# Early expert-row gathers given their own buffers per phase, with new pacing for gate loads, routing parts and weight splits

A Trainium2 kernel in Tile, reviewed for correctness before it was run.

## The reference

~~~python
import math
import jax, jax.numpy as jnp
from jax import lax
import numpy as np
D_MODEL = 1024
BATCH = 1
SEQ = 512
DEPTH = 1
CHUNK = 64
MIX_A_WIDTH = D_MODEL // 2
MIX_B_WIDTH = D_MODEL - MIX_A_WIDTH
A_GROUPS = 8
A_GROUP_DIM = MIX_A_WIDTH // A_GROUPS
A_BLOCK = 128
B_HEADS = 8
B_HEAD_DIM = MIX_B_WIDTH // B_HEADS
B_LEFT_CHUNKS = 8
B_BAND = (B_LEFT_CHUNKS + 1) * CHUNK
REL_CLIP = 128
PEER_HEADS = 8
PEER_NKEYS = 128
PEER_EXPERTS = PEER_NKEYS * PEER_NKEYS
PEER_QDIM = 256
PEER_HALF = PEER_QDIM // 2
PEER_TOPK = 16
PEER_TOKEN_BLOCK = 128
IN_COLS = 2 * MIX_A_WIDTH + 3 * MIX_B_WIDTH
EPS = 1e-6
NEG_INF = -1e30
kernel_name = "hybrid_gmlp_chunkattn_peer_block"
def rms_norm(x, g):
    xf = x.astype(jnp.float32)
    y = xf * lax.rsqrt(jnp.mean(xf * xf, axis=-1, keepdims=True) + EPS)
    return (y * g.astype(jnp.float32)).astype(x.dtype)
def gmlp_spatial_gating(u, v, norm_g, w_s, b_s):
    bsz, s, _ = u.shape
    u = jax.nn.gelu(u)
    v = rms_norm(jax.nn.gelu(v), norm_g)
    nblk = s // A_BLOCK
    v = v.reshape(bsz, nblk, A_BLOCK, A_GROUPS, A_GROUP_DIM)
    pos = jnp.arange(A_BLOCK)
    mask = (pos[None, :] // CHUNK) <= (pos[:, None] // CHUNK)
    w = jnp.where(mask[None], w_s, jnp.zeros_like(w_s)).astype(v.dtype)
    sp = jnp.einsum('gij,bnjgc->bnigc', w, v) + b_s.T.astype(v.dtype)[None, None, :, :, None]
    return u * sp.reshape(bsz, s, MIX_A_WIDTH)
def banded_chunk_attention(q, k, v, q_g, k_g, rel_bias):
    bsz, s, _ = q.shape
    nc = s // CHUNK
    pad = B_LEFT_CHUNKS * CHUNK
    q = rms_norm(q.reshape(bsz, nc, CHUNK, B_HEADS, B_HEAD_DIM), q_g)
    k = rms_norm(k.reshape(bsz, s, B_HEADS, B_HEAD_DIM), k_g)
    v = v.reshape(bsz, s, B_HEADS, B_HEAD_DIM)
    padw = ((0, 0), (pad, 0), (0, 0), (0, 0))
    kp = jnp.pad(k, padw).reshape(bsz, nc + B_LEFT_CHUNKS, CHUNK, B_HEADS, B_HEAD_DIM)
    vp = jnp.pad(v, padw).reshape(bsz, nc + B_LEFT_CHUNKS, CHUNK, B_HEADS, B_HEAD_DIM)
    band_idx = jnp.arange(nc)[:, None] + jnp.arange(B_LEFT_CHUNKS + 1)[None, :]
    kb = kp[:, band_idx].reshape(bsz, nc, B_BAND, B_HEADS, B_HEAD_DIM)
    vb = vp[:, band_idx].reshape(bsz, nc, B_BAND, B_HEADS, B_HEAD_DIM)
    scores = jnp.einsum('bcihd,bcjhd->bhcij', q, kb).astype(jnp.float32) * (B_HEAD_DIM ** -0.5)
    qi = jnp.arange(CHUNK)[:, None] + pad
    kj = jnp.arange(B_BAND)[None, :]
    rel_idx = jnp.clip(qi - kj, -REL_CLIP, REL_CLIP) + REL_CLIP
    bias = rel_bias.astype(jnp.float32)[:, rel_idx]
    valid = kj >= (pad - jnp.arange(nc)[:, None] * CHUNK)
    scores = scores + bias[None, :, None]
    scores = jnp.where(valid[None, None, :, None, :], scores, NEG_INF)
    p = jax.nn.softmax(scores, axis=-1).astype(v.dtype)
    out = jnp.einsum('bhcij,bcjhd->bcihd', p, vb)
    return out.reshape(bsz, s, MIX_B_WIDTH)
def peer_ffn(x, w_query, sub_keys, expert_u, expert_v):
    bsz, s, d = x.shape
    tokens = x.reshape(-1, PEER_TOKEN_BLOCK, d)
    def block(xb):
        q = (xb @ w_query).reshape(PEER_TOKEN_BLOCK, PEER_HEADS, 2, PEER_HALF)
        sc = jnp.einsum('thpd,hpkd->thpk', q, sub_keys).astype(jnp.float32)
        s_top, i_top = lax.top_k(sc, PEER_TOPK)
        cand = s_top[:, :, 0, :, None] + s_top[:, :, 1, None, :]
        cand_idx = i_top[:, :, 0, :, None] * PEER_NKEYS + i_top[:, :, 1, None, :]
        cand = cand.reshape(PEER_TOKEN_BLOCK, PEER_HEADS, PEER_TOPK * PEER_TOPK)
        cand_idx = cand_idx.reshape(PEER_TOKEN_BLOCK, PEER_HEADS, PEER_TOPK * PEER_TOPK)
        best, pos = lax.top_k(cand, PEER_TOPK)
        eidx = jnp.take_along_axis(cand_idx, pos, axis=-1)
        g = jax.nn.softmax(best, axis=-1)
        u = jnp.take(expert_u, eidx, axis=0)
        h = jax.nn.gelu(jnp.einsum('thkd,td->thk', u, xb))
        vv = jnp.take(expert_v, eidx, axis=0)
        return jnp.einsum('thk,thkd->td', (g * h.astype(jnp.float32)).astype(xb.dtype), vv)
    return lax.map(block, tokens).reshape(bsz, s, d)
def setup_inputs(seed: int = 0) -> dict:
    key = jax.random.key(seed)
    ks = jax.random.split(key, 16)
    f32 = jnp.float32
    nrm = lambda k, shape, sc: jax.random.normal(k, shape, f32) * sc
    return {
        "x": nrm(ks[0], (BATCH, SEQ, D_MODEL), 1.0),
        "ln_mix_g": 1.0 + nrm(ks[1], (DEPTH, D_MODEL), 0.02),
        "w_in": nrm(ks[2], (DEPTH, D_MODEL, IN_COLS), D_MODEL ** -0.5),
        "gmlp_norm_g": 1.0 + nrm(ks[3], (DEPTH, MIX_A_WIDTH), 0.02),
        "gmlp_w_s": nrm(ks[4], (DEPTH, A_GROUPS, A_BLOCK, A_BLOCK), A_BLOCK ** -0.5),
        "gmlp_b_s": 1.0 + nrm(ks[5], (DEPTH, A_GROUPS, A_BLOCK), 0.1),
        "q_norm_g": 1.0 + nrm(ks[6], (DEPTH, B_HEAD_DIM), 0.02),
        "k_norm_g": 1.0 + nrm(ks[7], (DEPTH, B_HEAD_DIM), 0.02),
        "rel_bias": nrm(ks[8], (DEPTH, B_HEADS, 2 * REL_CLIP + 1), 0.1),
        "w_out": nrm(ks[9], (DEPTH, D_MODEL, D_MODEL), D_MODEL ** -0.5),
        "ln_ffn_g": 1.0 + nrm(ks[10], (DEPTH, D_MODEL), 0.02),
        "peer_w_query": nrm(ks[11], (DEPTH, D_MODEL, PEER_HEADS * PEER_QDIM), D_MODEL ** -0.5),
        "peer_sub_keys": nrm(ks[12], (DEPTH, PEER_HEADS, 2, PEER_NKEYS, PEER_HALF), PEER_HALF ** -0.5),
        "peer_u": nrm(ks[13], (DEPTH, PEER_EXPERTS, D_MODEL), D_MODEL ** -0.5),
        "peer_v": nrm(ks[14], (DEPTH, PEER_EXPERTS, D_MODEL), 0.1),
    }
def reference(x, ln_mix_g, w_in, gmlp_norm_g, gmlp_w_s, gmlp_b_s, q_norm_g, k_norm_g, rel_bias,
              w_out, ln_ffn_g, peer_w_query, peer_sub_keys, peer_u, peer_v):
    a0, a1 = MIX_A_WIDTH, 2 * MIX_A_WIDTH
    q0, k0, v0 = a1, a1 + MIX_B_WIDTH, a1 + 2 * MIX_B_WIDTH
    for l in range(DEPTH):
        xn = rms_norm(x, ln_mix_g[l])
        proj = xn @ w_in[l]
        a_out = gmlp_spatial_gating(proj[..., :a0], proj[..., a0:a1],
                                    gmlp_norm_g[l], gmlp_w_s[l], gmlp_b_s[l])
        b_out = banded_chunk_attention(proj[..., q0:k0], proj[..., k0:v0], proj[..., v0:],
                                       q_norm_g[l], k_norm_g[l], rel_bias[l])
        x = x + jnp.concatenate([a_out, b_out], axis=-1) @ w_out[l]
        x = x + peer_ffn(rms_norm(x, ln_ffn_g[l]), peer_w_query[l], peer_sub_keys[l],
                         peer_u[l], peer_v[l])
    return x
_drawn_inputs = setup_inputs
def setup_inputs(seed=0):
    import zlib
    import numpy as np
    out = dict(_drawn_inputs(seed))
    spreads = {}
    factors = {'ln_mix_g': 3.742,
     'gmlp_norm_g': 23.152,
     'q_norm_g': 8.0,
     'k_norm_g': 8.0,
     'rel_bias': 23.138,
     'ln_ffn_g': 64.0,
     'gmlp_b_s': 3.573}
    for name, (base, spread) in spreads.items():
        noise = np.random.default_rng([zlib.crc32(name.encode()), seed]).standard_normal(out[name].shape)
        drawn = base * np.exp(spread * noise) if base else spread * noise
        out[name] = __import__('jax').numpy.asarray(drawn.astype(out[name].dtype))
    for name, factor in factors.items():
        out[name] = (out[name] * factor).astype(out[name].dtype)
    return out
~~~

## The kernel before

This version passed the check below.

Parts that the change does not touch are left out, as marked.

~~~python
import itertools
from contextlib import ExitStack
import concourse.bass as bass
import concourse.tile as tile
from concourse import mybir
from concourse.masks import make_identity
F32 = mybir.dt.float32
F32R = mybir.dt.float32r
BF16 = mybir.dt.bfloat16
I32 = mybir.dt.int32
U32 = mybir.dt.uint32
AF = mybir.ActivationFunctionType
ALU = mybir.AluOpType
AX = mybir.AxisListType
PSUM = bass.MemoryType.PSUM
DRAM = bass.MemoryType.DRAM
P = 128
D = 1024
S = 512
TT = S // P
KT = D // P
WA = 512
HB = 8
NH = 8
TOPK = 16
NK = 128
CH = 256
CW = 512
EPS = 1e-6
LOW = -3.0e38
NPAIR = [TOPK // (i + 1) for i in range(TOPK)]
NCAND = sum(NPAIR)
POFF = [sum(NPAIR[:i]) for i in range(TOPK)]
ROWS = [(i, NPAIR.index(n) + NPAIR.count(n)) for i, n in enumerate(NPAIR) if NPAIR.index(n) == i]
GT = 1
UX = 64
ND = TT - GT
T0 = GT * P
NDT = ND * P
NDU = NDT - UX
HS = NH * TOPK // 2
NB = 128
BC = 2
NCHK = NB // BC
ORDER = [*range(GT, TT), *range(GT)]
LAG = 3
RAW = 3
HI = 5
LO = 5
ROW = 4
ROWE = 4
LAGE = 3
BRIDGE = 8
EARLY = 3
LEAD = 2
ON_ACT = 2
AHEAD = 23
LAST = 3
SOME = 14
FILL = 1
DELAY = 6
SLACK = 4
PRIO = 400
PARTS = 4
ROUTE = 5
GB = 8
TC = 8
TG = 16
NG = NDT // TG
def bcast_rows(ap, n):
    return bass.AP(tensor=ap.tensor, offset=ap.offset, ap=[[0, P], [1, n]])
def hybrid_block(tc, x, ln1, w_in, gng, wsT, bsb, qkg, bias, w_out, ln2, wq, skT, uT, ud, vd, out):
    nc = tc.nc
    ctx = ExitStack()
    with ctx:
        const = ctx.enter_context(tc.tile_pool(name="const", bufs=1))
        wst = ctx.enter_context(tc.tile_pool(name="wst", bufs=2))
        ps_u = ctx.enter_context(tc.tile_pool(name="ps_u", bufs=2, space=PSUM))
        psa_ctx = ExitStack()
        ps_a = psa_ctx.enter_context(tc.tile_pool(name="ps_a", bufs=6, space=PSUM))
        dram = ctx.enter_context(tc.tile_pool(name="dram", bufs=1, space=DRAM))
        def pu():
            return ps_u.tile([P, 512], F32, name="pu", tag="pu")
        def pa():
            return ps_a.tile([P, 512], F32, name="pa", tag="pa")
        def big(tag, dt, bufs):
            return wst.tile([P, 1024], dt, name=tag, tag=tag, bufs=bufs)
        ident = const.tile([P, P], F32, name="ident")
        make_identity(nc, ident)
        iota_k = const.tile([P, P], F32, name="iota_k")
        nc.gpsimd.iota(iota_k, pattern=[[1, P]], base=0, channel_multiplier=0,
                       allow_small_or_imprecise_dtypes=True)
        loads = []
        def load_split(src, eng=nc.vector, **dims):
            raw = big("raw", F32, RAW)
            hi = big("hi", F32R, HI)
            lo = big("lo", F32R, LO)
            fold = (lambda v: v.rearrange("p (a b) -> p a b", **dims)) if dims else (lambda v: v)
            load = nc.sync.dma_start(fold(raw), src)
            loads[:] = [getattr(load, "ins", load)]
            nc.scalar.activation(hi, raw, AF.Copy)
            eng.tensor_tensor(lo, raw, hi.bitcast(F32), op=ALU.subtract)
            return fold(hi), fold(lo)
        def chunk_of(w, c, ch=CH, eng=nc.vector):
            n = 1024 // ch
            parts = [load_split(w[j * n * P:(j + 1) * n * P, c * ch:(c + 1) * ch]
                                .rearrange("(k p) n -> p k n", p=P), eng, b=ch) for j in range(KT // n)]
            def at(k, cols=slice(0, ch)):
                return tuple(v[:, k % n, cols] for v in parts[k // n])
# ... lines 110 to 114 left out
        def rms_scale(pool, ss, n, w):
            r = pool.tile([P, w], F32, name="rstd", tag=f"rstd{w}", bufs=2)
# ... lines 117 to 120 left out
        def norm_transposed(pool, tiles, gain, hi, lo, ts_=range(TT)):
            xs = {}
            for t in ts_:
                ss = pool.tile([P, 1], F32, name="ss", tag="ss", bufs=4)
                junk = pool.tile([P, D], BF16, name="junk", tag="junk", bufs=2)
                nc.scalar.activation(junk, tiles[t], AF.Square, accum_out=ss)
                r = rms_scale(pool, ss, D, 1)
                xt = pool.tile([P, D], F32, name="xs", tag="xs", bufs=4)
# ... lines 129 to 141 left out
        out_r = out.rearrange("(t p) d -> t p d", p=P)
        xn_ctx = ExitStack()
        xn = xn_ctx.enter_context(tc.tile_pool(name="xn", bufs=1))
        xh = xn.tile([P, KT, S], F32R, name="xh", tag="xh", bufs=1)
        xl = xn.tile([P, KT, S], F32R, name="xl", tag="xl", bufs=1)
        xm_ctx = ExitStack()
        xm = xm_ctx.enter_context(tc.tile_pool(name="xm", bufs=1))
        mh = xm.tile([P, KT, S], F32R, name="mh")
        ml = xm.tile([P, KT, S], F32R, name="ml")
        pre_ctx = ExitStack()
        pre = pre_ctx.enter_context(tc.tile_pool(name="pre", bufs=1))
        qkT = pre.tile([P, 8, S], F32, name="qkT")
        v_sb = [pre.tile([P, WA], F32, name=f"v_sb{t}") for t in range(TT)]
        vn = [pre.tile([P, WA], F32, name=f"vn{t}") for t in range(TT)]
        ugT = pre.tile([P, 4, S], F32, name="ugT")
        def token_major(lh, ll, w, evac, by_tile=False):
            if by_tile:
# ... lines 159 to 164 left out
                return
            pss = [pa() if t < 3 else pu() for t in range(TT)]
            for k in range(KT):
                for t in range(TT):
# ... lines 169 to 172 left out
        with tc.tile_pool(name="prea", bufs=1) as prea:
            warm = prea.tile([P, 1], F32, name="warm")
            nc.vector.memset(warm, 1.0)
            nc.scalar.activation(warm, warm, AF.Sqrt)
            g1 = prea.tile([P, D], F32, name="g1")
            x_t = []
            for t in range(TT):
                xt = prea.tile([P, D], F32, name="x_t", tag="xq", bufs=4)
                if t == 0:
                    nc.sync.dma_start(xt[:, 0:512], x_r[t][:, 0:512])
                    nc.scalar.dma_start(xt[:, 512:D], x_r[t][:, 512:D])
                    nc.sync.dma_start(g1, bcast_rows(ln1, D))
                else:
                    nc.sync.dma_start(xt, x_r[t])
                x_t.append(xt)
                if t == 0:
                    w0 = chunk_of(w_in, 2 * WA // CW, CW)
            qkgt = const.tile([P, 2], F32, name="qkgt")
            nc.sync.dma_start(qkgt, qkg)
            nc.vector.tensor_scalar(qkgt[:, 0:1], qkgt[:, 0:1], 0.125, None, op0=ALU.mult)
            norm_transposed(prea, x_t, g1, xh, xl)
            qk = [prea.tile([P, D], F32, name="qk", tag="xq", bufs=4) for t in range(TT)]
# ... lines 195 to 198 left out
            for t in range(TT):
                sq = prea.tile([P, D], F32, name="sq", tag="xs", bufs=4)
                nc.scalar.activation(sq, qk[t], AF.Square)
                ss = prea.tile([P, 16], F32, name="ssh", tag="ssh", bufs=2)
                nc.vector.reduce_sum(ss, sq.rearrange("p (h d) -> p h d", d=64), axis=AX.X)
                r = rms_scale(prea, ss, 64, 16)
                qn = prea.tile([P, D], F32, name="qn", tag="xs", bufs=4)
# ... lines 206 to 221 left out
        with tc.tile_pool(name="preb", bufs=1) as preb:
            wst_t = preb.tile([P, 8, P], F32, name="wst_t")
            nc.sync.dma_start(wst_t, wsT)
            nc.gpsimd.memset(wst_t[64:128, :, 0:64], 0.0)
            bst = preb.tile([P, 4, P], F32, name="bst")
            nc.sync.dma_start(bst, bsb)
            gngt = preb.tile([P, WA], F32, name="gngt")
            nc.gpsimd.dma_start(gngt, bcast_rows(gng, WA))
            def rows_of(h):
                return slice((h % 2) * 64, (h % 2) * 64 + 64)
            bts, sts, pes, pTs, pvs = [], {}, {}, {}, {}
            for h in range(HB):
                bt = preb.tile([P, S], F32, name=f"bt{h}")
                nc.sync.dma_start(bt, bias[h])
                nc.gpsimd.memset(bt[0:64, 448:512], -1.0e30)
                bts.append(bt)
            def scores(t, hs):
                if hs[0] == 0:
                    sts[t] = preb.tile([P, 2, HB], F32, name="st", tag="st", bufs=2)
                nk = (t + 1) * P
                pss = []
                for h in hs:
                    rows = rows_of(h)
                    ps = pa()
                    nc.tensor.matmul(ps[:, :nk], qkT[rows, h // 2, t * P:(t + 1) * P],
# ... lines 247 to 250 left out
            def weights(t, h, ps):
                st = sts[t]
                nk = (t + 1) * P
                sc = preb.tile([P, S], F32, name="sc", tag="sc", bufs=2)
                nc.vector.tensor_tensor_reduce(sc[:, :nk], ps[:, :nk], bts[h][:, S - nk:], -1.0, -LOW,
                                               op0=ALU.add, op1=ALU.min, accum_out=st[:, 0, h:h + 1])
                pe = preb.tile([P, S], F32, name="pe", tag="pe", bufs=2 * LAG + 1)
# ... lines 258 to 262 left out
            def transposed(t, h):
# ... lines 264 to 268 left out
                pT = preb.tile([P, S], F32, name="pT", tag="pT", bufs=3)
                nc.scalar.copy(pT[:, :nk], pt[:, :nk])
                pTs[t, h] = pT
            def values(t, hs):
# ... lines 273 to 277 left out
                for j in range(t + 1):
                    for h, pT in zip(hs, pTh):
                        nc.tensor.matmul(pv[rows_of(h), pair], v_sb[j][:, h * 64:(h + 1) * 64],
                                         pT[:, j * P:(j + 1) * P], start=j == 0, stop=j == t)
            def mixed(t):
# ... lines 283 to 286 left out
            def gate_values():
# ... lines 288 to 291 left out
                for t in range(TT):
                    ss = preb.tile([P, 1], F32, name="ss", tag="ss", bufs=4)
                    junk = preb.tile([P, WA], BF16, name="junk", tag="junk", bufs=2)
# ... lines 295 to 329 left out
            with tc.manual_schedule(engines={mybir.EngineType.PE}):
                for i in range(len(steps) + LAG + 3):
                    if i < len(steps):
                        scores(*steps[i])
                    next(fill, None)
                    if i == len(steps) - 1:
                        gated_values()
                    if 0 <= i - LAG < len(steps):
                        t, hs = steps[i - LAG]
                        for h in hs:
                            transposed(t, h)
                    if 0 <= i - LAG - 1 < len(steps):
                        t, hs = steps[i - LAG - 1]
                        values(t, hs)
                    if 0 <= i - LAG - 2 < len(steps) and steps[i - LAG - 2][1][1] == HB - 1:
                        mixed(steps[i - LAG - 2][0])
                for _ in fill:
                    pass
        pre_ctx.close()
        xbp = ctx.enter_context(tc.tile_pool(name="xbp", bufs=1, side="right"))
        xch = xbp.tile([P, KT, NDU], F32R, name="xch")
        xcl = xbp.tile([P, KT, NDU], F32R, name="xcl")
        xbh = xn.tile([P, KT, S], F32R, name="xbh", tag="xh", bufs=1)
        xbl = xn.tile([P, KT, S], F32R, name="xbl", tag="xl", bufs=1)
        x2d = dram.tile([TT, P, D], F32, name="x2d")
        xbd = dram.tile([2, P, D], F32, name="xbd")
        with tc.tile_pool(name="prec", bufs=1) as preb:
            g2row = preb.tile([P, D], F32, name="g2row")
            nc.gpsimd.dma_start(g2row, bcast_rows(ln2, D))
            x2 = []
            for t in range(TT):
                xt = preb.tile([P, D], F32, name="x2", tag="x2", bufs=TT)
                nc.sync.dma_start(xt, x_r[t])
                x2.append(xt)
            def residual(c):
# ... lines 365 to 368 left out
            for t in ORDER:
                nc.sync.dma_start(x2d[t], x2[t])
            with tc.high_priority(offset=PRIO):
                xs = norm_transposed(preb, x2, g2row, xbh, xbl, ORDER)
            nc.sync.dma_start(xbd[0], xs[0])
            nc.sync.dma_start(xbd[1], xs[TT - 1])
        xm_ctx.close()
        psa_ctx.close()
        ps_x = ctx.enter_context(tc.tile_pool(name="ps_x", bufs=1, space=PSUM))
        ps_a = ctx.enter_context(tc.tile_pool(name="ps_b", bufs=4, space=PSUM))
        def px():
            return ps_x.tile([P, D], F32, name="px", tag="px")
        rt = ctx.enter_context(tc.tile_pool(name="rt", bufs=1, side="right"))
        eidx = rt.tile([P, TT, NH * TOPK], F32, name="eidx")
        gate = rt.tile([P, TT, NH * TOPK], F32, name="gate")
        eint = rt.tile([P, NH * TOPK], I32, name="eint")
        hw = rt.tile([P, NH * TOPK], F32, name="hw")
        actp = ctx.enter_context(tc.tile_pool(name="actp", bufs=1, side="right"))
        acts = {}
        gat_ctx = ExitStack()
        gat = gat_ctx.enter_context(tc.tile_pool(name="gat", bufs=1, side="right"))
        xbu = px()
        row = gat.tile([P, D], F32, name="rowe", tag="rowe", bufs=ROWE)
        for i in range(P // UX):
            nc.sync.dma_start(row[i * UX:(i + 1) * UX, :], xbd[1, P - UX:, :])
        nc.scalar.copy(xbu[:, 0:512], row[:, 0:512])
        nc.scalar.copy(xbu[:, 512:], row[:, 512:])
        eu = gat.tile([P, HS], F32, name="eu")
        eui = gat.tile([P, HS], I32, name="eui")
        du = gat.tile([P, HS], F32, name="du")
        dots = gat.tile([P, NH // 2, 2, TOPK], F32, name="dots")
        early, issued = [], []
        def gather_early(n):
            for j in early[:n]:
                row = gat.tile([P, D], F32, name="rowe", tag="rowe", bufs=ROWE)
                nc.gpsimd.indirect_dma_start(out=row, out_offset=None, in_=ud,
                                             in_offset=bass.IndirectOffsetOnAxis(ap=eui[:, j:j + 1], axis=0))
                issued.append((j, row))
            del early[:n]
        def dots_early(lag):
            while len(issued) > lag:
                j, row = issued.pop(0)
                nc.vector.scalar_tensor_tensor(row, row, 1.0, xbu, op0=ALU.mult, op1=ALU.mult,
                                               accum_out=du[:, j:j + 1])
        def indices_early(h):
            js = slice(h // 2 * TOPK, (h // 2 + 1) * TOPK)
            nc.gpsimd.dma_start(eu[0:P - UX, js], eidx[P - UX:P, TT - 1, (h + 1) * TOPK:(h + 2) * TOPK])
            nc.scalar.copy(eu[P - UX:P, js], eidx[P - UX:P, TT - 1, h * TOPK:(h + 1) * TOPK])
        def ready_early(h):
            js = slice(h // 2 * TOPK, (h // 2 + 1) * TOPK)
            nc.scalar.copy(eui[:, js], eu[:, js])
            early.extend(range(js.start, js.stop))
        def weights_early(part):
            own = slice(P - UX, P)
            d = du.rearrange("p (a k) -> p a k", k=TOPK)
            if part == 0:
                nc.vector.tensor_copy(dots[own, :, 0, :], d[own])
                nc.gpsimd.dma_start(dots[own, :, 1, :], d[0:P - UX])
            else:
                nc.scalar.activation(dots[own], dots[own], AF.Gelu_apprx_tanh)
                nc.vector.tensor_tensor(gate[own, TT - 1, :], gate[own, TT - 1, :],
                                        dots[own].rearrange("p a b k -> p (a b k)"), op=ALU.mult)
        ready, begun, more = [], [], []
        def split_tile(i, eng):
            c, b = divmod(i, BC)
            if b == 0:
                slot = c % (AHEAD + 1)
                acts[c] = (actp if slot < SOME else more[0]).tile([P, BC, NDU], F32, name="act", tag=f"act{slot}")
            ready.append((c, b, load_split(uT[i], eng, b=P)))
        def multiply_tile(whole=False):
            c, b, (hi, lo) = ready.pop(0)
            ps = pu()
            for k in range(KT):
                x2 = (xbh[:, k, T0:T0 + NDU], xbl[:, k, T0:T0 + NDU]) if whole else (xch[:, k, :], xcl[:, k, :])
                mm3(ps[:, :NDU], (hi[:, k, :], lo[:, k, :]), x2, k == 0, k == KT - 1)
            begun.append((c, b, ps))
        def activate_tile():
            c, b, ps = begun.pop(0)
            nc.scalar.activation(acts[c][:, b, :], ps[:, :NDU], AF.Gelu_apprx_tanh)
        def first_products(i, n, eng=nc.vector, whole=False):
            for j in range(i, i + n):
                split_tile(j, eng)
                multiply_tile(whole)
                activate_tile()
                yield
        bits = rt.tile([P, 6], U32, name="bits")
        for i in range(6):
            nc.vector.memset(bits[:, i:i + 1], 1 << i)
        routing = ExitStack()
        rq = routing.enter_context(tc.tile_pool(name="rq", bufs=1))
        s0d = dram.tile([NH, P, 2 * NK], F32, name="s0d")
        def top16(val, pos, src, scratch):
            nc.vector.max(val[:, 0:8], src)
            nc.vector.max_index(pos[:, 0:8], val[:, 0:8], src)
            nc.vector.match_replace(scratch, val[:, 0:8], src, LOW)
            nc.vector.max(val[:, 8:16], scratch)
            nc.vector.max_index(pos[:, 8:16], val[:, 8:16], scratch)
        def keys(pool, n):
            return (pool.tile([P, 2, n, 2, TOPK], F32, name="top", tag="top", bufs=2),
                    pool.tile([P, n, 2, TOPK], U32, name="pos", tag="pos", bufs=2))
        def best_keys(pool, top, pos, u, p2, src):
            rep = pool.tile([P, NK], F32, name="rep", tag="rep", bufs=2)
            top16(top[:, 0, u, p2, :], pos[:, u, p2, :], src, rep)
        def pairs(pool, top, pos, n):
            nc.scalar.activation(top[:, 1, :, 0, :], pos[:, :, 0, :], AF.Copy, scale=float(NK))
            nc.scalar.copy(top[:, 1, :, 1, :], pos[:, :, 1, :])
            cand = pool.tile([P, 2, n, NCAND], F32, name="cand", tag="cand", bufs=2)
            a = top.rearrange("p a t q r -> p (a t) q r")
            c = cand.rearrange("p a t n -> p (a t) n")
# ... lines 478 to 484 left out
        def choose(pool, cand, n, best, to, mask, tree):
            nc.gpsimd.tensor_copy(tree, cand[:, 1, :, None, 0:32].to_broadcast([P, n, TOPK, 32]))
            bpos = pool.tile([P, n, TOPK], U32, name="bpos", tag="bpos", bufs=2)
            for t in range(n):
                rep = pool.tile([P, NCAND], F32, name="rep2", tag="rep2", bufs=2)
# ... lines 490 to 495 left out
            for i in reversed(range(6)):
                if i == 5:
                    m = NCAND - 32
                    other = cand[:, 1, :, None, 32:NCAND].to_broadcast([P, n, TOPK, m])
                else:
                    m = 1 << i
                    other = tree[:, :, :, m:2 * m]
# ... lines 503 to 505 left out
        def softmax(pool, best, n):
            full = [P, n, TOPK]
            ex = pool.tile(full, F32, name="ex")
            nc.vector.tensor_tensor(ex, best, best[:, :, 0:1].to_broadcast(full), op=ALU.subtract)
            nc.scalar.activation(ex, ex, AF.Exp)
            zs = pool.tile([P, n], F32, name="zs")
# ... lines 512 to 514 left out
        def candidates(h):
            w = chunk_of(wq, h, eng=nc.gpsimd)
            skt = rq.tile([P, 2, NK], F32, name="skt", tag="skt", bufs=2)
            nc.sync.dma_start(skt, skT[:, 2 * h:2 * h + 2, :])
            top, pos = keys(rq, ND)
            qts = []
            for p2 in range(2):
# ... lines 522 to 525 left out
                qt = rq.tile([P, S], F32, name="qt", tag="qt", bufs=2)
                nc.scalar.copy(qt, ps)
                qts.append(qt)
            fill = first_products((len(acts)) * BC, FILL * BC, nc.gpsimd, True)
            next(fill, None)
            s0 = rq.tile([P, 2, NK], F32, name="s0", tag="s0", bufs=2)
            for p2 in range(2):
                sp = pa()
                for t in range(TT):
                    nc.tensor.matmul(sp[:, t * P:(t + 1) * P], qts[p2][:, t * P:(t + 1) * P],
                                     skt[:, p2, :], start=True, stop=True)
                sc = rq.tile([P, ND, NK], F32, name="scr", tag="scr", bufs=2)
                nc.scalar.copy(sc, sp.rearrange("p (t n) -> p t n", n=NK)[:, GT:, :])
                nc.scalar.copy(s0[:, p2, :], sp[:, 0:NK])
                for t in range(ND):
                    best_keys(rq, top, pos, t, p2, sc[:, t, :])
            nc.scalar.dma_start(s0d[h], s0.rearrange("p a n -> p (a n)"))
            for _ in fill:
                pass
            return pairs(rq, top, pos, ND)
        for _ in first_products(0, BC, nc.vector, True):
            pass
        cands = []
        for h in range(NH + 1):
            if h > 2 and h % 2 == 1:
                ready_early(h - 3)
            dots_early(0)
            gather_early(EARLY)
            if h < NH:
                cands.append(candidates(h))
            else:
                for _ in first_products(len(acts) * BC, BRIDGE, nc.gpsimd, True):
                    pass
            if h > 0:
                hs = slice((h - 1) * TOPK, h * TOPK)
                mask = pa()[:, 0:6 * ND * TOPK].bitcast(U32)
                tree = rq.tile([P, ND, TOPK, 32], F32, name="tree", tag="tree", bufs=1)
                choose(rq, cands.pop(0), ND, gate[:, GT:, hs], eidx[:, GT:, hs], mask, tree)
                if h % 2 == 0:
                    indices_early(h - 2)
            if h == 4:
                nc.gpsimd.tensor_copy(xch, xbh[:, :, T0:T0 + NDU])
                nc.gpsimd.tensor_copy(xcl, xbl[:, :, T0:T0 + NDU])
        softmax(rq, gate[:, GT:, :].rearrange("p t (h k) -> p (t h) k", k=TOPK), ND * NH)
        ready_early(NH - 2)
        routing.close()
        xn_ctx.close()
        gd = dram.tile([NB // GB, P, NG, GB * TG], F32, name="gd")
        more.append(ctx.enter_context(tc.tile_pool(name="more", bufs=1)))
        gp_ctx = ExitStack()
        gp = gp_ctx.enter_context(tc.tile_pool(name="gp", bufs=1))
        def indices_of(t):
            ei = gp.tile([P, NH * TOPK], I32, name="ei", tag="ei", bufs=1)
            ii = gp.tile([P, 2, NH * TOPK], I32, name="ii", tag="ii", bufs=1)
            ff = gp.tile([P, 2, NH * TOPK], F32, name="ff", tag="ff", bufs=2)
            nc.scalar.copy(ei, eidx[:, t, :])
            nc.vector.tensor_scalar(ii[:, 0, :], ei, 7, None, op0=ALU.logical_shift_right)
            nc.vector.tensor_scalar(ii[:, 1, :], ei, NK - 1, None, op0=ALU.bitwise_and)
            nc.scalar.copy(ff, ii)
            return ff
        def gates_of(t, ff):
            ps = pa()
            nc.tensor.transpose(ps[:, 0:P], ff[:, 0, :], ident)
            nc.tensor.transpose(ps[:, P:2 * P], ff[:, 1, :], ident)
            nc.tensor.transpose(ps[:, 2 * P:3 * P], gate[:, t, :], ident)
            it = ps[:, 0:2 * P].rearrange("p (a t) -> p a t", a=2)
            gt = gp.tile([P, P], F32, name="gt", tag="gt", bufs=2)
            nc.scalar.copy(gt, ps[:, 2 * P:3 * P])
            ni = gp.tile([P, P], F32, name="ni", tag="ni", bufs=2)
            nc.scalar.activation(ni, ps[:, 0:P], AF.Copy, scale=-1.0)
            return it, ni, gt
        def second_one_hot(g, c):
# ... lines 598 to 600 left out
            bm = gp.tile([P, TC, P], F32, name="bm", tag="bm", bufs=LEAD + 1)
            nc.vector.tensor_tensor(bm, iota_k[:, None, :].to_broadcast(full),
                                    it[:, 1, ts_, None].to_broadcast(full), op=ALU.is_equal)
            nc.gpsimd.tensor_tensor(bm, bm, gt[:, ts_, None].to_broadcast(full), op=ALU.mult)
            return bm
        def first_one_hot(g, c):
# ... lines 607 to 609 left out
            am = gp.tile([P, TC, P], F32, name="am", tag="am", bufs=LEAD + 1)
# ... lines 611 to 617 left out
        def products(am, bm, c, st):
            for q in range(TC // 4):
# ... lines 620 to 623 left out
                t0 = (c * TC + 4 * q) % TG
                nc.scalar.copy(st[:, :, t0:t0 + 4], ps.rearrange("p (t b) -> p b t", b=NB))
        def store(n, st):
            nc.scalar.dma_start(gd[:, :, n, :].rearrange("q p f -> p q f"),
                                st.rearrange("p (q b) t -> p q (b t)", b=GB))
        def rows_of_v(c):
            return [load_split(vd.rearrange("(a b) d -> a b d", b=NB)[:, c * BC + b, :]) for b in range(BC)]
        steps = NDT // TC
        per = P // TC
        weights, bms, ams, gs, ff = {}, {}, {}, {}, {}
        i0 = len(acts) * BC
        split = i0
        def split_next(eng=nc.gpsimd):
            nonlocal split
            if split < AHEAD * BC:
                split_tile(split, eng)
                split += 1
        engines = {getattr(mybir.EngineType, e) for e in ("PE", "DVE", "Activation", "Pool")}
        own = steps - UX // TC
        with tc.manual_schedule(engines=engines):
            ff[0] = indices_of(GT)
            split_next()
            gs[0] = gates_of(GT, ff.pop(0))
            split_next()
            for n in range(steps + LEAD):
                t, c = divmod(n, per)
                if n < steps:
                    bms[n] = second_one_hot(gs[t], c)
                if n >= LEAD:
                    m = n - LEAD
                    if m * TC % TG == 0:
                        st = gp.tile([P, NB, TG], F32, name="gst", tag="gst", bufs=2)
                    products(ams.pop(m), bms.pop(m), m % per, st)
                    if (m + 1) * TC % TG == 0:
                        store(m * TC // TG, st)
                while begun:
                    activate_tile()
                if n < steps:
                    ams[n] = first_one_hot(gs[t], c)
                if n < own - 7:
                    gather_early(n % 2 + 1 if len(early) > own - 7 - n else 1)
                dots_early(LAGE)
                if t + 1 < ND:
                    if c == per - 5:
                        ff[t + 1] = indices_of(GT + t + 1)
                    if c == per - 2:
                        gs[t + 1] = gates_of(GT + t + 1, ff[t + 1])
                if n == own - 7:
                    assert not early
                    dots_early(0)
                    weights_early(0)
                if n == own - 5:
                    weights_early(1)
                if n == own - 1:
                    gs[t] = gates_of(GT + t, ff.pop(t))
                here = LEAD + (AHEAD * BC - i0 - LAST * BC - LEAD) * (n + 1) // steps
                while split - len(ready) - i0 < min(here, AHEAD * BC - i0 - LAST * BC):
                    multiply_tile()
                    split_next(nc.vector if split % 2 else nc.gpsimd)
            while ready:
                if split == AHEAD * BC and not weights:
                    weights[0] = rows_of_v(0)
                multiply_tile()
                split_next(nc.vector)
                if len(begun) > 1:
                    activate_tile()
            while begun:
# ... lines 691 to 693 left out
        ep = ctx.enter_context(tc.tile_pool(name="ep", bufs=1))
        xb0 = ep.tile([P, D], F32, name="xb0")
        nc.gpsimd.dma_start(xb0, xbd[0])
        acc0 = ep.tile([P, D], F32, name="acc0")
        nc.gpsimd.dma_start(acc0, x2d[0])
        def route_gathered(b):
            n = NH // PARTS
            sc = ep.tile([P, n, 2, NK], F32, name="sc0", tag="sc0", bufs=1)
            (nc.sync if b else nc.gpsimd).dma_start(sc.rearrange("p h a n -> p h (a n)"), s0d[b * n:(b + 1) * n].rearrange("h p a -> p h a"))
            top, pos = keys(ep, n)
            for h in range(n):
# ... lines 705 to 708 left out
            mask = ep.tile([P, 6 * n * TOPK], U32, name="mask", tag="mask", bufs=1)
            tree = ep.tile([P, D], F32, name="tree", tag="row", bufs=ROW)
# ... lines 711 to 714 left out
        def gather_u(j):
            row = ep.tile([P, D], F32, name="row", tag="row", bufs=ROW)
            nc.gpsimd.indirect_dma_start(out=row, out_offset=None, in_=ud,
                                         in_offset=bass.IndirectOffsetOnAxis(ap=eint[:, j:j + 1], axis=0))
            nc.vector.scalar_tensor_tensor(row, row, 1.0, xb0, op0=ALU.mult, op1=ALU.mult,
                                           accum_out=hw[:, j:j + 1])
            if j % TOPK == TOPK - 1:
# ... lines 722 to 724 left out
        def gather_v(j):
            row = ep.tile([P, D], F32, name="row", tag="row", bufs=ROW)
            nc.gpsimd.indirect_dma_start(out=row, out_offset=None, in_=vd,
                                         in_offset=bass.IndirectOffsetOnAxis(ap=eint[:, j:j + 1], axis=0))
            nc.vector.scalar_tensor_tensor(acc0, row, hw[:, j:j + 1], acc0, op0=ALU.mult, op1=ALU.add)
        gathers = []
        for h in range(NH + 1):
# ... lines 732 to 736 left out
        def gather_some(n):
            for _ in range(min(n, len(gathers))):
                f, j = gathers.pop(0)
                f(j)
        acx = px()
        accs = [[acx[:, 0:512], acx[:, 512:]]] + [[pa() for _ in range(2)] for _ in range(ND - 1)]
        gcs = {}
        def load_gates(q, eng):
            gcs[q] = ep.tile([P, NG, GB, TG], F32, name="gc", tag="gc", bufs=2)
            eng.dma_start(gcs[q].rearrange("p n b t -> p (n b t)"), gd[q].rearrange("p n f -> p (n f)"))
        def second_product(c):
            w = weights.pop(c) if c in weights else rows_of_v(c)
            if c == 0:
                load_gates(0, nc.gpsimd)
            gc = gcs[c * BC // GB]
            act = acts.pop(c)
            wh = ep.tile([P, BC, NDT], F32R, name="wh", tag="wh", bufs=2)
            wl = ep.tile([P, BC, NDT], F32R, name="wl", tag="wl", bufs=2)
            for b in range(BC):
                bb = (c * BC + b) % GB
                av = act[:, b, :].rearrange("p (n t) -> p n t", t=TG)
                nc.vector.tensor_tensor(av, av, gc[:, 0:NDU // TG, bb, :], op=ALU.mult)
            nc.scalar.activation(wh[:, :, 0:NDU], act, AF.Copy)
            mark = nc.vector.tensor_tensor(wl[:, :, 0:NDU], act, wh[:, :, 0:NDU].bitcast(F32), op=ALU.subtract)
            if c * BC % GB == BC and c * BC + GB < NB:
                with tc.issue_after(loads[-1]):
                    load_gates(c * BC // GB + 1, nc.sync)
            b0 = (c * BC) % GB
            gu = gc[:, NDU // TG:, b0:b0 + BC, :]
            hu, lu = (w_[:, :, NDU:].rearrange("p b (n t) -> p n b t", t=TG) for w_ in (wh, wl))
            nc.scalar.activation(hu, gu, AF.Copy)
            nc.vector.tensor_tensor(lu, gu, hu.bitcast(F32), op=ALU.subtract)
            order = [(b, t) for b in range(BC) for t in range(ND)]
            if c == NCHK - 1:
                order.sort(key=lambda bt: bt[1])
            for b, t in order:
                first = c == 0 and b == 0
                last = c == NCHK - 1 and b == BC - 1
                tok = slice(t * P, (t + 1) * P)
                for half in range(2):
                    ds_ = slice(half * 512, (half + 1) * 512)
                    nc.tensor.matmul(accs[t][half], wh[:, b, tok], w[b][0][:, ds_], start=first, stop=False)
                    nc.tensor.matmul(accs[t][half], wh[:, b, tok], w[b][1][:, ds_], start=False, stop=False)
                for half in range(2):
                    ds_ = slice(half * 512, (half + 1) * 512)
                    nc.tensor.matmul(accs[t][half], wl[:, b, tok], w[b][0][:, ds_], start=False, stop=last)
            return mark
        total = len(gathers)
        weight = 2 * NCHK - AHEAD
        with tc.manual_schedule(engines={mybir.EngineType.PE}):
            for c in range(NCHK):
                with tc.high_priority(offset=PRIO):
                    mark = second_product(c)
                    if c + AHEAD < NCHK:
                        for b in range(BC):
                            eng = nc.gpsimd if c < PARTS * ROUTE and b == 0 else nc.vector
                            for _ in first_products((c + AHEAD) * BC + b, 1, eng):
                                pass
                if c % ROUTE == 0 and c < PARTS * ROUTE:
                    route_gathered(c // ROUTE)
                passed = c + 1 + min(c + 1, NCHK - AHEAD)
                with tc.issue_after(mark.ins if hasattr(mark, "ins") else mark):
                    gather_some(min(total, total * max(0, passed - DELAY) // (weight - SLACK - DELAY))
                                - (total - len(gathers)))
            gather_some(len(gathers))
        nc.sync.dma_start(out_r[0], acc0)
        for t in range(ND):
            res = ep.tile([P, D], F32, name="res", tag="row", bufs=ROW)
            nc.sync.dma_start(res, x2d[GT + t])
            for half in range(2):
                ds_ = slice(half * 512, (half + 1) * 512)
                nc.vector.tensor_tensor(res[:, ds_], res[:, ds_], accs[t][half], op=ALU.add)
            nc.sync.dma_start(out_r[GT + t], res)
def layouts(inputs):
    import numpy as np
    f = {k: np.asarray(v) for k, v in inputs.items()}
    diff = np.arange(P)[:, None] + 384 - np.arange(S)[None, :]
    rel = np.clip(diff, -128, 128) + 128
    a = {
# ... lines 816 to 822 left out
        "qkg": np.stack([np.tile(f["q_norm_g"][0], 2), np.tile(f["k_norm_g"][0], 2)], axis=1),
# ... lines 824 to 827 left out
        "skT": f["peer_sub_keys"][0].transpose(3, 0, 1, 2).reshape(P, 2 * NH, NK),
        "uT": f["peer_u"][0].reshape(P, NB, KT, P).transpose(1, 3, 2, 0).reshape(NB, P, KT * P),
        "ud": f["peer_u"][0],
        "vd": f["peer_v"][0],
    }
    return {k: np.ascontiguousarray(v) for k, v in a.items()}
def kernel(**inputs):
# ... lines 835 to 838 left out
    for name, a in layouts(inputs).items():
        arrays[f"in_{name}"] = a
        args.append(nc.dram_tensor(f"in_{name}", a.shape, mybir.dt.from_np(a.dtype), kind="ExternalInput").ap())
    args.append(nc.dram_tensor("out_0", (S, D), F32, kind="ExternalOutput").ap())
# ... lines 843 to 847 left out
~~~

## The change

The change gathers more of the early expert rows while the routing phase runs, using eight row buffers in the routing pool, so that the one-hot phase needs only one gather per step from four buffers in its own pool. All early dot products of the routing phase are drained before that pool closes. In the second-product loop, the gate blocks are prefetched one chunk earlier, the routing parts are spaced six chunks apart, and all weight splits move to the vector engine.

~~~diff
--- before.py
+++ after.py
@@ -47,12 +47,13 @@
 RAW = 3
 HI = 5
 LO = 5
 ROW = 4
+ROWA = 8
 ROWE = 4
 LAGE = 3
 BRIDGE = 8
-EARLY = 3
+EARLY = 6
 LEAD = 2
 ON_ACT = 2
 AHEAD = 23
 LAST = 3
@@ -61,9 +62,9 @@
 DELAY = 6
 SLACK = 4
 PRIO = 400
 PARTS = 4
-ROUTE = 5
+ROUTE = 6
 GB = 8
 TC = 8
 TG = 16
 NG = NDT // TG
@@ -387,9 +388,11 @@
         acts = {}
         gat_ctx = ExitStack()
         gat = gat_ctx.enter_context(tc.tile_pool(name="gat", bufs=1, side="right"))
         xbu = px()
-        row = gat.tile([P, D], F32, name="rowe", tag="rowe", bufs=ROWE)
+        routing = ExitStack()
+        rq = routing.enter_context(tc.tile_pool(name="rq", bufs=1))
+        row = rq.tile([P, D], F32, name="rowe", tag="rowe", bufs=ROWA)
         for i in range(P // UX):
             nc.sync.dma_start(row[i * UX:(i + 1) * UX, :], xbd[1, P - UX:, :])
         nc.scalar.copy(xbu[:, 0:512], row[:, 0:512])
         nc.scalar.copy(xbu[:, 512:], row[:, 512:])
@@ -397,11 +400,11 @@
         eui = gat.tile([P, HS], I32, name="eui")
         du = gat.tile([P, HS], F32, name="du")
         dots = gat.tile([P, NH // 2, 2, TOPK], F32, name="dots")
         early, issued = [], []
-        def gather_early(n):
+        def gather_early(n, rows_of, n_rows):
             for j in early[:n]:
-                row = gat.tile([P, D], F32, name="rowe", tag="rowe", bufs=ROWE)
+                row = rows_of.tile([P, D], F32, name="rowe", tag="rowe", bufs=n_rows)
                 nc.gpsimd.indirect_dma_start(out=row, out_offset=None, in_=ud,
                                              in_offset=bass.IndirectOffsetOnAxis(ap=eui[:, j:j + 1], axis=0))
                 issued.append((j, row))
             del early[:n]
@@ -453,10 +456,8 @@
                 yield
         bits = rt.tile([P, 6], U32, name="bits")
         for i in range(6):
             nc.vector.memset(bits[:, i:i + 1], 1 << i)
-        routing = ExitStack()
-        rq = routing.enter_context(tc.tile_pool(name="rq", bufs=1))
         s0d = dram.tile([NH, P, 2 * NK], F32, name="s0d")
         def top16(val, pos, src, scratch):
             nc.vector.max(val[:, 0:8], src)
             nc.vector.max_index(pos[:, 0:8], val[:, 0:8], src)
@@ -549,9 +550,9 @@
         for h in range(NH + 1):
             if h > 2 and h % 2 == 1:
                 ready_early(h - 3)
             dots_early(0)
-            gather_early(EARLY)
+            gather_early(EARLY, rq, ROWA)
             if h < NH:
                 cands.append(candidates(h))
             else:
                 for _ in first_products(len(acts) * BC, BRIDGE, nc.gpsimd, True):
@@ -567,8 +568,9 @@
                 nc.gpsimd.tensor_copy(xch, xbh[:, :, T0:T0 + NDU])
                 nc.gpsimd.tensor_copy(xcl, xbl[:, :, T0:T0 + NDU])
         softmax(rq, gate[:, GT:, :].rearrange("p t (h k) -> p (t h) k", k=TOPK), ND * NH)
         ready_early(NH - 2)
+        dots_early(0)
         routing.close()
         xn_ctx.close()
         gd = dram.tile([NB // GB, P, NG, GB * TG], F32, name="gd")
         more.append(ctx.enter_context(tc.tile_pool(name="more", bufs=1)))
@@ -660,9 +662,9 @@
                     activate_tile()
                 if n < steps:
                     ams[n] = first_one_hot(gs[t], c)
                 if n < own - 7:
-                    gather_early(n % 2 + 1 if len(early) > own - 7 - n else 1)
+                    gather_early(1, gp, ROWE)
                 dots_early(LAGE)
                 if t + 1 < ND:
                     if c == per - 5:
                         ff[t + 1] = indices_of(GT + t + 1)
@@ -757,11 +759,13 @@
                 av = act[:, b, :].rearrange("p (n t) -> p n t", t=TG)
                 nc.vector.tensor_tensor(av, av, gc[:, 0:NDU // TG, bb, :], op=ALU.mult)
             nc.scalar.activation(wh[:, :, 0:NDU], act, AF.Copy)
             mark = nc.vector.tensor_tensor(wl[:, :, 0:NDU], act, wh[:, :, 0:NDU].bitcast(F32), op=ALU.subtract)
-            if c * BC % GB == BC and c * BC + GB < NB:
+            if c == 1:
                 with tc.issue_after(loads[-1]):
-                    load_gates(c * BC // GB + 1, nc.sync)
+                    load_gates(1, nc.sync)
+            elif c * BC % GB == 0 and 0 < c * BC < NB - GB:
+                load_gates(c * BC // GB + 1, nc.sync)
             b0 = (c * BC) % GB
             gu = gc[:, NDU // TG:, b0:b0 + BC, :]
             hu, lu = (w_[:, :, NDU:].rearrange("p b (n t) -> p n b t", t=TG) for w_ in (wh, wl))
             nc.scalar.activation(hu, gu, AF.Copy)
@@ -787,12 +791,10 @@
             for c in range(NCHK):
                 with tc.high_priority(offset=PRIO):
                     mark = second_product(c)
                     if c + AHEAD < NCHK:
-                        for b in range(BC):
-                            eng = nc.gpsimd if c < PARTS * ROUTE and b == 0 else nc.vector
-                            for _ in first_products((c + AHEAD) * BC + b, 1, eng):
-                                pass
+                        for _ in first_products((c + AHEAD) * BC, BC):
+                            pass
                 if c % ROUTE == 0 and c < PARTS * ROUTE:
                     route_gathered(c // ROUTE)
                 passed = c + 1 + min(c + 1, NCHK - AHEAD)
                 with tc.issue_after(mark.ins if hasattr(mark, "ins") else mark):
~~~

## The check

The check is the build for the chip, then a run in the instruction-level simulator with its race detector on. The run must end, and the outputs must be finite and agree with the reference within bounds. The ways it can end:

A. it passes
B. a data race: two accesses to the same memory (SBUF, PSUM or DRAM) that nothing orders, a PSUM bank conflict among them
C. a semaphore race: a wait that different increments can meet, or an increment or clear that is not ordered with a wait and can change what the wait sees
D. deadlock or hang: instructions wait on each other for ever, whether the build finds the cycle, the simulator stops, or the run times out
E. NaN or inf turns up in an output or on the way
F. wrong values: finite, but they differ from the reference by more than the check allows
G. a read of memory that was never written or still holds another tile's data, or an access out of bounds
H. the build refuses the kernel: no space, an operand or instruction that the hardware rules do not allow, or a check of the builder such as low-precision accumulation
I. the chip stops the program with an error

## The review, before the run

**Early gather count (`assert not early`).**
- `ready_early` adds 16 indices at h = 3, 5 and 7, and 16 more after the loop.
- With `EARLY = 6`, the list length after each gather is 10, 4, 14, 8, 18, 12 for h = 3 to 8. That is 36 issued.
- The last `ready_early(NH - 2)` raises the remainder to 28.
- In the one-hot phase `steps = 48` and `own = 40`, so `if n < own - 7` holds for n = 0..32. That gives 33 single gathers, which cover 28.
- The assertion at n = 33 holds. `dots_early(0)` there completes `du` before `weights_early(0)` reads it.

**Row buffers in routing.** Each trip runs `dots_early(0)` before `gather_early(EARLY, rq, ROWA)`, so at most six rows are pending in eight slots. The first `rowe` tile, which feeds `xbu`, is read by two scalar copies and then released. The six rows of h = 8 are consumed by the new `dots_early(0)` before `routing.close()`, so no row of `rq` is read after its pool ends.

**Row buffers in the one-hot phase.** Four engines keep program order there, so a slot cycle is the danger. Gather n reuses the slot of row n−4. With `LAGE = 3`, the dot of row n−4 is issued at trip n−1, ahead of it in the code. For the row slot, Pool in trip n therefore waits only on DVE work of an earlier trip. This is looser than before, when two gathers could be issued in one step.

**SBUF space, bytes per partition.** This place deserves the least trust, because `rq` grows by 32 KiB.
- Left side: const about 1056, `wst` 13 × 4096 = 53248, `xn` 32768.
- Right side: `xbp` 20480, `rt` 5152, `actp` 14 × 2560 = 35840, `gat` 1280.
- `rq`: rows 32768, and the visible remainder about 25600 (tree 6144, qt 4096, scr 3072, cand 2432 and smaller tiles).
- The sum is about 208200, against about 208 KiB usable (per the Trainium skill's SBUF page).
- The unchanged `ep` phase already needs about 210600 by the same count and built, so routing stays below an accepted footprint. Hidden lines would have to hold several KiB of extra tiles to break it.
- The `gp` phase is neutral: 16 KiB leaves `gat` and enters `gp`.
- `rq` opens earlier in the code, but no other left-side pool opens or closes in between, so the close order still nests.

**Gate blocks.** `load_gates` now runs at c = 0 (q = 0), c = 1 (q = 1) and c = 4, 8, …, 56 (q = 2..15). That is all 16 blocks, and each is loaded before its first use at c = 4q.
- The tag has two slots. At c = 4 block 2 takes block 0's slot, whose last readers are the multiplies and `hu`/`lu` of c = 3.
- `gc` at c = 4 is already `gcs[1]`, and Tile orders the DMA after the old readers.
- The load may hold the SP queue until c = 3 finishes. Chunk 3's inputs come earlier in the code, so no cycle closes.
- Dropping `issue_after` removes an ordering preference and no data dependency.

**Routing parts.** `ROUTE = 6` puts parts at c = 0, 6, 12 and 18, each before that trip's `gather_some`. Gathers issued by c = 5, 11 and 17 number 16, 48 and 80. Even if all were `gather_u`, these stay within the 32, 64 and 96 indices already routed. No `eint` column is read unwritten.

**Checked and safe.**
- The parameter `rows_of` shadows the earlier function only inside `gather_early`.
- `first_products((c + AHEAD) * BC, BC)` generates the same tiles in the same order.
- Splitting on DVE instead of GpSimd is the same fp32 subtraction.
- `acts` slots are unchanged: 13 chunks exist before `more` is filled, below `SOME = 14`.
- PSUM allocation is untouched. `xbu` is last read at n = 33, before `acx` reuses its banks.
- There are no manual semaphores. Tile derives the waits for every tile and DRAM access touched here.

Chances: A 91%, B 1%, C 0.5%, D 2.5%, E 0.5%, F 1%, G 1%, H 2%, I 0.5%.
Forecast: A.

## The result

The version passed the check. It also gave the right result on a Trainium2 chip.

## An earlier try

An earlier version of this change deadlocked:

~~~text
DeadlockException: Deadlock detected!
Tile raw_4483 (needed by I-4486, InstDMACopy from kernel.py::100) is waiting for a slot of tag 'raw' (without tag= or offset=, a tile's tag is its name) of pool 'wst' (bufs=3); all of that tag's slots are held by raw_4390, raw_4404, raw_4452.
If the tiles on a line above must be live at the same time, raise bufs= for their tag or give some of them another tag.
  line 844, in kernel: with tile.TileContext(nc) as tc:
~~~

From that version to this one:

~~~diff
--- before.py
+++ after.py
@@ -563,18 +563,19 @@
                 tree = rq.tile([P, ND, TOPK, 32], F32, name="tree", tag="tree", bufs=1)
                 choose(rq, cands.pop(0), ND, gate[:, GT:, hs], eidx[:, GT:, hs], mask, tree)
                 if h % 2 == 0:
                     indices_early(h - 2)
             if h == 4:
                 nc.gpsimd.tensor_copy(xch, xbh[:, :, T0:T0 + NDU])
                 nc.gpsimd.tensor_copy(xcl, xbl[:, :, T0:T0 + NDU])
         softmax(rq, gate[:, GT:, :].rearrange("p t (h k) -> p (t h) k", k=TOPK), ND * NH)
         ready_early(NH - 2)
+        dots_early(0)
         routing.close()
         xn_ctx.close()
         gd = dram.tile([NB // GB, P, NG, GB * TG], F32, name="gd")
         more.append(ctx.enter_context(tc.tile_pool(name="more", bufs=1)))
         gp_ctx = ExitStack()
         gp = gp_ctx.enter_context(tc.tile_pool(name="gp", bufs=1))
         def indices_of(t):
             ei = gp.tile([P, NH * TOPK], I32, name="ei", tag="ei", bufs=1)
             ii = gp.tile([P, 2, NH * TOPK], I32, name="ii", tag="ii", bufs=1)
~~~

## Why

**Rows carried over the pool boundary.** This place decides the result. The rows gathered during routing used to live in `gat`, a pool that stays open across both phases. They now live in `rq`, which `routing.close()` ends, and `gp` and `more` open afterwards on the same side.

Trip h = 8 issues six gathers into `rq`. The new `dots_early(0)` before `routing.close()` puts all six dot products ahead of every `gp` tile in code order, and outside the `manual_schedule` block.

The earlier try lacked only that line, and it deadlocked when the kernel was built.
- Without the line, the six rows reach `dots_early(LAGE)` in the one-hot loop.
- Trip 0 gathers a seventh row and issues four dots. Trips 1 and 2 issue one dot each. The last `rq` row is therefore read in trip 2.
- The first writes of `gp` tiles come earlier in code: `indices_of(GT)` before the loop, then `bm` and `am` in trip 0, before that trip's dots.
- The likely cycle follows from that order. A `gp` write placed over an `rq` row waits for the row's dot, and the dot stands behind that write, or behind work that needs it, in an engine order the code fixes.

The tool text names a symptom. `raw_4483` waits for a slot held by `raw_4390`, `raw_4404` and `raw_4452`. Tiles of one tag are first written in code order, so the holders come before the waiter. A holder is freed by the readers in `load_split`: `nc.scalar.activation(hi, raw, AF.Copy)` and the subtract after it. Inside the one-hot block those readers run on engines with fixed order, so a stuck instruction ahead of them keeps the slots full.

**Number of early gathers.** With `EARLY = 6`, six trips issue 36 of 64 gathers and leave 28. `if n < own - 7:` allows 33 single gathers, so `assert not early` holds. With `EARLY = 5`, 34 would remain and the assertion would stop the build, by one row (not run).

**Row slots in the one-hot loop.** `gather_early(1, gp, ROWE)` uses four slots. `dots_early(LAGE)` leaves three rows pending, so the dot on row n−4 is issued in trip n−1, before gather n asks for that slot.

**Gate blocks.** Loads run at c = 0, at c = 1, and at c = 4, 8, …, 56, for blocks 0, 1 and 2 to 15. At c = 4, block 2 reuses the slot of block 0, whose last readers are in trip c = 3, earlier in code. Had the bound let c = 60 in, it would have asked for block 16 of 16 (not run).

**Routing parts.** With `ROUTE = 6`, 16, 48 and 80 gathers are issued before the parts at c = 6, 12 and 18. By then 32, 64 and 96 indices are routed. These counts take `gathers` to hold 256 entries; its building loop is partly left out.

**Not settled.** The first blocked instruction is not printed. The build shows that SBUF space sufficed, but not the margin.

## On a chip

The version gave the right result on a Trainium2 chip, so correctness there rests on a reported run. No time on the chip is shown. The Trainium skill's SBUF page says a VectorE instruction with two SBUF inputs contends with GpSimd instructions that read SBUF, so what moving the weight splits to the vector engine gains or costs is open.

## The review in hindsight

The forecast was right. The deciding step was this: "The six rows of h = 8 are consumed by the new `dots_early(0)` before `routing.close()`, so no row of `rq` is read after its pool ends." The earlier try, which differs by that one line, confirms that the line matters.

That step is right, but the reason it gives is incomplete. It names a read after the pool's end, whereas the earlier try, without the line, failed as a deadlock at build time. Cycles were weighed inside the one-hot loop ("a slot cycle is the danger") and for the gate loads. The argument was not carried across the pool boundary, where, without the new line, the first writes of `gp` precede the carried dots in the code; `ii` and `bm` are written on the vector engine, which also runs the dots and whose order the block fixes. That order can be read from `indices_of(GT)`, `second_one_hot` and the place of `dots_early(LAGE)` in the trip.

The review put the least trust in SBUF space. The build accepted the footprint. The pool boundary deserved that rank more. The counts for the gathers, the gate blocks and the routing parts stand as far as the printed lines show.

## What to carry to other kernels

When a buffer moves from a long-lived pool to one that closes between phases, list the tiles still pending at the close and issue their last readers before it. If the next phase fixes engine order, compare the new pool's first writes with those readers in code order; in the earlier try, six carried rows were enough for a deadlock. The tag in a deadlock report may be a symptom: here the report named `raw`, and the cure was draining reads of another tag before its pool closed.
